# A change to a kernel

A Trainium2 kernel in raw Bass for eight cores. Each change is traced through the code before it is run; then its result is given, and at the end why.

## The inputs

From the reference program:

~~~python
D_MODEL = 1024
BATCH = 32
SEQ = 256
DEPTH = 4
DEC_BATCH = 2
DEC_SEQ = 2048
PAST_LEN = 256
GRID_W = 64
N_HEADS = 8
HEAD_DIM = 64
ATTN_WIDTH = N_HEADS * HEAD_DIM
CONV_WIDTH = D_MODEL // 2
CONV_K = 3
D_FF = 4 * D_MODEL
WIN_R = 8
WIN_C = 16
Q_BLOCK = 128
IN_COLS = 3 * ATTN_WIDTH + 3 * CONV_WIDTH + 2 * D_MODEL
SPLIT_POINTS = (ATTN_WIDTH, 2 * ATTN_WIDTH, 3 * ATTN_WIDTH,
                3 * ATTN_WIDTH + CONV_WIDTH, 3 * ATTN_WIDTH + 2 * CONV_WIDTH,
                3 * ATTN_WIDTH + 3 * CONV_WIDTH, 3 * ATTN_WIDTH + 3 * CONV_WIDTH + D_MODEL)
SCALE = HEAD_DIM ** -0.5
ALPHA = (2.0 * DEPTH) ** 0.25
BETA = (8.0 * DEPTH) ** -0.25
LN_EPS = 1e-5
def setup_inputs(seed: int = 0) -> dict:
    key = jax.random.key(seed)
    ks = jax.random.split(key, 32)
    n = jax.random.normal
    f32 = jnp.float32
    d = D_MODEL
    return {
        'x_prompt': n(ks[0], (BATCH, SEQ, d), f32),
        'x_sample': n(ks[1], (DEC_BATCH, DEC_SEQ, d), f32),
        'cache_k': n(ks[2], (DEC_BATCH, DEPTH, N_HEADS, PAST_LEN, HEAD_DIM), f32),
        'cache_v': n(ks[3], (DEC_BATCH, DEPTH, N_HEADS, PAST_LEN, HEAD_DIM), f32),
        'c': n(ks[4], (DEC_BATCH, d), f32),
        'c_ctx': n(ks[5], (d,), f32),
        'w_mod': n(ks[6], (DEPTH, d, 6 * d), f32) * (0.5 * d ** -0.5),
        'b_mod': n(ks[7], (DEPTH, 6 * d), f32) * 0.01,
        'w_in': n(ks[8], (DEPTH, d, IN_COLS), f32) * d ** -0.5,
        'rpb': n(ks[9], (DEPTH, N_HEADS, 2 * WIN_R - 1, 2 * WIN_C - 1), f32) * 0.5,
        'conv_w': n(ks[10], (DEPTH, CONV_K, CONV_WIDTH), f32) * CONV_K ** -0.5,
        'conv_b': n(ks[11], (DEPTH, CONV_WIDTH), f32) * 0.01,
        'w_attn_proj': n(ks[12], (DEPTH, ATTN_WIDTH, d), f32) * ATTN_WIDTH ** -0.5,
        'w_conv_proj': n(ks[13], (DEPTH, CONV_WIDTH, d), f32) * CONV_WIDTH ** -0.5,
        'w_o': n(ks[14], (DEPTH, d, d), f32) * (BETA * d ** -0.5),
        'ln1_g': 1.0 + 0.01 * n(ks[15], (DEPTH, d), f32),
        'ln1_b': 0.01 * n(ks[16], (DEPTH, d), f32),
        'w1': n(ks[17], (DEPTH, d, D_FF), f32) * d ** -0.5,
        'b1': 0.01 * n(ks[18], (DEPTH, D_FF), f32),
        'w2': n(ks[19], (DEPTH, D_FF, d), f32) * (BETA * D_FF ** -0.5),
        'b2': 0.01 * n(ks[20], (DEPTH, d), f32),
        'ln2_g': 1.0 + 0.01 * n(ks[21], (DEPTH, d), f32),
        'ln2_b': 0.01 * n(ks[22], (DEPTH, d), f32),
    }
~~~

## The kernel

This version passes the check below. Parts that the changes do not touch are left out, as marked.

~~~python
import numpy as np
from contextlib import ExitStack
import concourse.bass as bass
import concourse.mybir as mybir
from concourse.bass_utils import run_bass_kernel_spmd
F32 = mybir.dt.float32
BF16 = mybir.dt.bfloat16
AF = mybir.ActivationFunctionType
ALU = mybir.AluOpType
D = 1024
DEPTH = 4
H = 8
# ... lines 13 to 29 left out
TOP_ROWS = 18
JW = {0: (0, 2), 1: (0, 4), 2: (0, 6), 3: (0, 8), 4: (0, 8), 5: (2, 8), 6: (4, 8), 7: (6, 8)}
TO = {3: 0, 4: 8, 0: 16, 2: 18, 1: 24, 6: 28, 7: 32, 5: 34}
TO_EDGE = {4: 40, 5: 48}
NBLK = 56
QBLK = 14
UNITS = ("A0", "A1", "A2", "A3", "A4", "A5", "U0", "U1", "U2", "U3", "G0", "G1", "G2", "G3", "G4", "G5", "G6", "B0", "B1", "M0", "M1", "M2")
UNITS_OF = {"k": ("A0", "A1"), "v": ("A4", "A2"), "q": ("A3", "A5"), "u": ("A0", "A1"), "cg": ("A4", "A2"),
# ... lines 38 to 45 stand in the diff
        + tuple(f"x_in{t}" for t in range(5)) + tuple(f"spill{t}" for t in range(4))
        + tuple(f"stage{k}" for k in range(NSC)) + tuple("w_" + u for u in UNITS))
CO = {}
_at = 0
for _n, _w in (("bmod", 192), ("l1g", 32), ("l1b", 32), ("l2g", 32), ("l2b", 32), ("b1", 128), ("b2", 32), ("cw", 48),
               ("cb", 16), ("ctxb", 1), ("cond", 16), ("flag", 8)):
    CO[_n] = _at
    _at += _w
NCONST = _at
class Counts:
# ... lines 56 to 58 left out
    def sig(self, sem, *names, by=1):
        self.reached[sem] = self.reached.get(sem, 0) + by
# ... lines 61 to 63 left out
    def at(self, *name):
        if self.table is None:
            return self.sems["pe_out"], 1
        sem, value = self.table[name]
        return self.sems[sem], value
class Ring:
    def __init__(self, n):
        self.n, self.order, self.place = n, [], {}
    def take(self, *name):
        self.place[name] = len(self.order)
        self.order.append(name)
# ... lines 75 to 79 left out
class Places:
    def __init__(self):
        self.last, self.had, self.where = {}, {}, {}
        self.turn = 0
    def take(self, places, *name):
        self.where[name] = tuple(places)
        self.had[name] = [self.last[p] for p in places if p in self.last]
        for p in places:
            self.last[p] = name
    def rotate(self, *name):
        self.take((self.turn % 7,), *name)
# ... lines 91 to 97 left out
def tile_steps(l, t):
# ... lines 99 to 112 left out
    steps = []
    for g in groups:
# ... lines 115 to 129 left out
        steps.append((pieces, masks, off))
    return both + steps
def beats(l):
    steps = []
    for hp in range(4):
        for t in full_tiles(l):
            ts = tile_steps(l, t)
            for n, (pieces, masks, cols) in enumerate(ts):
                steps.append((hp, t, pieces, masks, cols, n == 0, n == len(ts) - 1))
    groups = [(kind, cc, t) for kind in ("u", "cg") for t, _ in z_tiles(l) for cc in range(4)]
    mods = list(range(4, 12)) if l == 0 else []
    units = []
    for n, w in enumerate(groups):
        if n < 4 * len(mods) and n % 4 == 3:
            units += [("mod", 0, mods[n // 4], 0), ("mod", 0, mods[n // 4], 1)]
        units += [w + (0,), w + (1,)]
    share = [3 if b >= 2 and steps[b - 2][5] else 1 for b in range(len(steps))]
    total, upto, between = sum(share), 0, []
    for b in range(len(steps)):
        between.append(units[upto * len(units) // total:(upto + share[b]) * len(units) // total])
        upto += share[b]
# ... lines 151 to 156 stand in the diff
def plan():
    bank, unit = Places(), Places()
    R = {"p": Ring(NPB), "pt": Ring(NPT), "sc": Ring(NSC)}
    for g in range(4):
        for kh in range(2):
            unit.take((("G0", "G1", "G2", "G3", "G4", "G5", "G6", "U3")[2 * g + kh],), "mod", 0, g, kh)
        bank.rotate("mod", 0, g)
    def use(l, w):
        for kh, u in enumerate(UNITS_OF[w]):
            unit.take((u,), w, l, kh)
# ... lines 167 to 169 left out
    def scratch(l, which, t):
        for n in ("mean", "rstd", "nmr"):
            R["sc"].take(n, l, which, t)
    def kv(l, t, n, norm):
        for i in range(4):
            bank.rotate("k", l, t, i)
            if t < 4:
                R["sc"].take("k", l, t, i)
        if norm is not None:
            sums(l - 1, 2, norm)
        for i in range(n // 128):
            bank.rotate("v", l, t, i)
            if t < 4:
                R["sc"].take("v", l, t, i)
        if norm is not None:
            scratch(l - 1, 2, norm)
    for l in range(DEPTH):
        tiles = full_tiles(l)
        last = tiles[-1]
# ... lines 189 to 200 left out
        steps, between = beats(l)
        nacc = 0
        for b in range(len(steps) + 3):
            if 3 <= b:
                hp, t, last_step = steps[b - 3][0], steps[b - 3][1], steps[b - 3][6]
                if last_step:
                    R["sc"].take("rden", l, hp, t)
            if b < len(steps):
                bank.take((0, 1) if b % 2 == 0 else (2, 3), "s", l, b)
                R["p"].take(l, b)
                for kind, i, j, half in between[b]:
                    if kind == "mod":
                        unit.take((("A3", "A5")[half],), "mod", 0, j, half)
                        if half == 0:
                            bank.take((7,), "mod", 0, j)
                    elif half == 0:
                        bank.take((7,), kind, l, i, j)
            if 2 <= b < len(steps) + 2:
                hp, t, first = steps[b - 2][0], steps[b - 2][1], steps[b - 2][5]
                if first:
                    bank.take((4 + 2 * (nacc % 2),), "acc", l, hp, t, 0)
                    bank.take((5,), "acc", l, hp, t, 1)
# ... lines 223 to 225 left out
        for half in range(2):
            for t in tiles:
                for ol in range(4):
                    bank.rotate("ga", l, t, half * 4 + ol)
                    R["pt"].take("ga", l, t, half * 4 + ol)
                    if half == 1:
                        R["sc"].take("conv", l, t, ol)
                        bank.rotate("bg", l, t, ol)
                    bank.rotate("ap", l, t, half * 4 + ol)
        for w in ("gc0", "cp0", "gc1", "cp1", "wo"):
            use(l, w)
        for half in range(2):
            for t in tiles:
                for ol in range(4):
                    bank.rotate("gc", l, t, half * 4 + ol)
                    R["pt"].take("gc", l, t, half * 4 + ol)
                    bank.rotate("cp", l, t, half * 4 + ol)
                    R["pt"].take("gconv", l, t, half * 4 + ol)
        for n, t in enumerate(tiles):
            for oc in range(8):
# ... lines 246 to 248 left out
                bank.rotate("wo", l, t, oc)
        def w1(g, t, norm=None):
            for fc in range(8):
                if norm is not None and fc == 4:
                    sums(l, 1, norm)
                    scratch(l, 1, norm)
                bank.rotate("w1", l, g, t, fc)
                R["pt"].take("w1", l, g, t, fc)
        items = mlp_items(l)
        for g in range(4):
            for n in range(4):
                unit.take((W1_UNITS[g % 2][n],), "w1", l, g, n)
            for n in range(4):
                unit.take((W2_UNITS[g % 2][n],), "w2", l, g, n)
        if l + 1 < DEPTH:
            use(l + 1, "k")
            use(l + 1, "v")
            use(l + 1, "q")
        def mod_half(k):
            m = mod_halves(l, k)
            if m:
                unit.take((MOD_UNITS[(2 * m[0] + m[1]) % 4],), "mod", l + 1, *m)
                if m[1] == 0:
                    bank.take((7,), "mod", l + 1, m[0])
        w1(*items[0], last)
        for k, (g, t) in enumerate(items):
            if k + 1 < len(items):
                w1(*items[k + 1])
            mod_half(2 * k)
            for oc in range(8):
                if g == 3 and t != tiles[0] and oc == 4:
                    sums(l, 2, tiles[tiles.index(t) - 1])
                    scratch(l, 2, tiles[tiles.index(t) - 1])
                bank.rotate("w2", l, g, t, oc)
            mod_half(2 * k + 1)
        if l + 1 == DEPTH:
            sums(l, 2, last)
            scratch(l, 2, last)
    return bank, unit, R
def emit(table):
    nc = bass.Bass("TRN2", target_bir_lowering=False)
    def din(name, shape, dt=F32):
        return nc.dram_tensor(name, list(shape), dt, kind="ExternalInput").ap()
    def dout(name, shape):
        return nc.dram_tensor(name, list(shape), F32, kind="ExternalOutput").ap()
# ... lines 294 to 304 left out
    w1_d = din("w1", [DEPTH, D, DFF])
    w2_d = din("w2", [DEPTH, DFF, D])
# ... lines 307 to 319 left out
    SCR = sb("SCR", [128, NSC * 512], F32)
# ... lines 321 to 352 left out
    sig, at = C.sig, C.at
    bank, unit, R = plan()
# ... lines 355 to 357 left out
    def wunit(*name):
        return PLACE[unit.where[name][0]].rearrange("p (k n) -> p k n", k=4)
    def wsem(*name):
        return "w_" + unit.where[name][0]
# ... lines 362 to 366 left out
    der = lambda kind, t, c: DER[:, kind, cond(t), c:c + 1]
# ... lines 368 to 370 left out
    def vslot(chunk):
        return (chunk - 2) % 17
# ... lines 373 to 381 left out
    def tensor_program(e):
# ... lines 383 to 385 left out
        def group(name, n, halves, lhs, rhs, part=None, chunks=None):
            if not part:
                claim(*name)
            nk = 4 * len(halves)
            for kc in range(nk) if part is None else range(4 * part, 4 * part + 4):
                w = wunit(*halves[kc // 4])[:, kc % 4, :]
# ... lines 392 to 395 left out
        def loaded(*halves):
            for w in halves:
                e.wait_ge(*at("w", *w))
        def mod_half_group(l, g, half):
            if half == 0:
                for kh in range(2):
                    e.wait_ge(*at("w", "mod", l, g, kh))
                claim("mod", l, g)
            for fl in (2 * half, 2 * half + 1):
                for kc in range(8):
                    mm = e.matmul(ps("mod", l, g)[:, 2 * fl:2 * fl + 2],
                                  lhsT=wunit("mod", l, g, kc // 4)[:, kc % 4, fl * 128:(fl + 1) * 128], rhs=SCB[:, kc, :],
                                  start=(kc == 0), stop=(kc == 7))
            if half:
                mm.then_inc(*sig("pe_out", ("w_read", "mod", l, g, 0), ("w_read", "mod", l, g, 1), ("psg", "mod", l, g)))
        def kv(l, t, n, last, norm):
# ... lines 412 to 417 left out
            for i in range(4):
                mm = group(("k", l, t, i), n, wk, lambda w, kc: w[:, i * 128:(i + 1) * 128], lambda w, kc: HM[:, kc, tok(t, n)],
                           chunks=("h", l, t) if t < 4 and i == 0 else None)
                mm.then_inc(*sig("pe_out", ("psg", "k", l, t, i), *([("w_read",) + w for w in wk] if last and i == 3 else [])))
# ... lines 422 to 425 left out
            for i in range(n // 128):
                mm = group(("v", l, t, i), 512, wv, lambda w, kc: HM[:, kc, TS[t] + i * 128:TS[t] + (i + 1) * 128], lambda w, kc: w)
                mm.then_inc(*sig("pe_out", ("psg", "v", l, t, i),
                                 *([("w_read",) + w for w in wv] if last and i == n // 128 - 1 else [])))
        def q_group(l, hp, t, last):
# ... lines 431 to 434 left out
            mm.then_inc(*sig("pe_out", ("psg", "q", l, hp, t), *([("w_read",) + w for w in wq] if last else [])))
        def z_group(kind, l, cc, t, n, half, first, last):
            wz = [(kind, l, 0), (kind, l, 1)]
            if first:
                loaded(*wz)
            mm = group((kind, l, cc, t), n, wz, lambda w, kc: w[:, cc * 128:(cc + 1) * 128], lambda w, kc: HM[:, kc, tok(t, n)],
                       half)
            if half:
                mm.then_inc(*sig("pe_out", ("psg", kind, l, cc, t), *([("w_read",) + w for w in wz] if last else [])))
        def attention(l):
            steps, between = beats(l)
            tiles = full_tiles(l)
            zt = z_tiles(l)
            e.wait_ge(*at("kctx", l))
# ... lines 449 to 460 stand in the diff
                    claim("s", l, b)
                    if first:
                        e.wait_ge(*at("q", l, hp, t))
                    pair = PS[b % 2]
                    for src, idx, q0, q1, off in pieces:
                        for h in range(2):
                            lo, hi = 64 * h, 64 * h + 64
                            if src == "k":
                                lhs = KT[lo:hi, hp, idx * 128:(idx + 1) * 128]
                            else:
                                lhs = KCX[lo:hi, hp, idx * 128:(idx + 1) * 128]
# ... lines 472 to 478 stand in the diff
                    prob = PB[R["p"].slot(l, b - 2)]
                    if first:
                        claim("acc", l, hp, t, 0)
                        claim("acc", l, hp, t, 1)
                    for n, (src, idx, q0, q1, off) in enumerate(pieces):
                        begin, end = first and n == 0, last and n == len(pieces) - 1
                        for part in range(2):
                            for h in range(2):
                                if part:
                                    lhs = ONES[:, 0:64]
                                elif src == "k":
                                    lhs = V[:, vslot(idx), hp, 128 * h:128 * h + 64]
                                else:
                                    lhs = VCX4[:, idx, hp, 128 * h:128 * h + 64]
                                mm = e.matmul(ps("acc", l, hp, t, part)[64 * h:64 * h + 64, q0:q1], lhsT=lhs,
                                              rhs=prob[:, h, off:off + q1 - q0], start=begin, stop=end)
                        if end:
# ... lines 496 to 503 stand in the diff
                for half in range(2):
                    wg = [(f"{gn}{half}", l, 0), (f"{gn}{half}", l, 1)]
                    wp = [(f"{pn}{half}", l, 0)]
                    wb = [("bg", l, 0), ("bg", l, 1)]
                    for t in tiles:
                        n = TN[t]
                        end = t == tiles[-1]
                        for ol in range(4):
                            oc = half * 4 + ol
# ... lines 513 to 516 left out
                            mm.then_inc(*sig("pe_out", ("psg", gn, l, t, oc),
                                             *([("w_read",) + w for w in wg] if end and ol == 3 else [])))
                            if rnd == 0 and half == 1:
# ... lines 520 to 523 left out
                                mm.then_inc(*sig("pe_out", ("psg", "bg", l, t, ol),
                                                 *([("w_read",) + w for w in wb] if end and ol == 3 else [])))
                            if t == 0 and ol == 0:
                                loaded(*wp)
                            if half == 0 and ol == 0:
# ... lines 529 to 531 left out
                            mm.then_inc(*sig("pe_out", ("psg", pn, l, t, oc), *([("proj", l, rnd)] if end and oc == 7 else []),
                                             *([("w_read",) + w for w in wp] if end and ol == 3 else [])))
        def wo(l, t, last, norm):
            ww = [[("wo", l, ch * 2 + kh) for kh in range(2)] for ch in range(2)]
# ... lines 536 to 538 left out
            for oc in range(8):
                if norm is not None and oc == 4:
                    ln_sums(l, 1, norm)
                mm = group(("wo", l, t, oc), TN[t], ww[oc // 4], lambda w, kc: w[:, (oc % 4) * 128:(oc % 4) * 128 + 128],
                           lambda w, kc: g1v(t, kc))
                mm.then_inc(*sig("pe_out", ("psg", "wo", l, t, oc), *([("wo", l, t)] if oc == 7 else []),
                                 *([("w_read",) + w for w in ww[0] + ww[1]] if last and oc == 7 else [])))
# ... lines 546 to 555 left out
        def w1(l, g, t, last, norm=None):
            ww = [[("w1", l, g, ch * 2 + kh) for kh in range(2)] for ch in range(2)]
            if t == 0:
                loaded(*ww[0], *ww[1])
            for fc in range(8):
                if norm is not None and fc == 4:
                    ln_sums(l, 1, norm)
                mm = group(("w1", l, g, t, fc), TN[t], ww[fc // 4], lambda w, kc: w[:, (fc % 4) * 128:(fc % 4) * 128 + 128],
                           lambda w, kc: HM[:, kc, tok(t)], chunks=("h2", l, t) if g == 0 and fc == 0 else None)
                mm.then_inc(*sig("pe_out", ("psg", "w1", l, g, t, fc),
                                 *([("w_read",) + w for w in ww[0] + ww[1]] if last and fc == 7 else [])))
        def w2(l, g, t, k, last, norm):
            ww = [[("w2", l, g, ch * 2 + kh) for kh in range(2)] for ch in range(2)]
# ... lines 569 to 571 left out
            for oc in range(8):
                if norm is not None and oc == 4:
                    ln_sums(l, 2, norm)
                mm = group(("w2", l, g, t, oc), TN[t], ww[oc // 4], lambda w, kc: w[:, (oc % 4) * 128:(oc % 4) * 128 + 128],
                           lambda w, kc: HID[k % 2][:, kc, 0:TN[t]])
                mm.then_inc(*sig("pe_out", ("psg", "w2", l, g, t, oc), *([("ff_read", l, k)] if oc == 7 else []),
                                 *([("w_read",) + w for w in ww[0] + ww[1]] if last and oc == 7 else [])))
        def mod_half(l, k):
            m = mod_halves(l, k)
            if m:
                mod_half_group(l + 1, *m)
        e.wait_ge(*at("cond"))
        e.wait_ge(*at("ones"))
        for g in range(4):
            mod_half_group(0, g, 0)
            mod_half_group(0, g, 1)
        for l in range(DEPTH):
            tiles = full_tiles(l)
            kvt = kv_tiles(l)
            for n, (t, nk) in enumerate(kvt):
                kv(l, t, nk, n == len(kvt) - 1, full_tiles(l - 1)[-1] if n == 0 and l else None)
            for hp in range(4):
                for t in tiles:
                    q_group(l, hp, t, hp == 3 and t == tiles[-1])
            attention(l)
            gates(l)
            for n, t in enumerate(tiles):
                wo(l, t, n == len(tiles) - 1, tiles[n - 1] if n else None)
            items = mlp_items(l)
            w1(l, 0, tiles[0], False, tiles[-1])
            for k, (g, t) in enumerate(items):
                if k + 1 < len(items):
                    w1(l, *items[k + 1], items[k + 1][1] == tiles[-1])
                mod_half(l, 2 * k)
                w2(l, g, t, k, t == tiles[-1], tiles[tiles.index(t) - 1] if g == 3 and t != tiles[0] else None)
                mod_half(l, 2 * k + 1)
        ln_sums(DEPTH - 1, 2, full_tiles(DEPTH - 1)[-1])
    def scalar_program(e):
        def staged(name, n):
            freed = R["sc"].before(*name)
            if freed:
                if freed[0] in "kv":
                    e.wait_ge(*at("stg_out", *freed))
                else:
# ... lines 616 to 618 left out
        def k_evict(l, t, i, n, last):
# ... lines 620 to 623 left out
            e.activation(out=KT[:, i, tok(t, n)], in_=ps(*name)[:, 0:n], func=AF.Identity).then_inc(
                *sig("act_out", ("psg_read",) + name, *([("k_in", l)] if last else [])))
        def v_evict(l, t, i, last):
# ... lines 627 to 633 left out
            e.activation(out=V[:, vslot(TS[t] // 128 + i), :, :].rearrange("p h (s f) -> p h s f", s=3)[:, :, 0:3:2, :],
                         in_=ps(*name).rearrange("p (h s f) -> p h s f", h=4, s=2), func=AF.Identity).then_inc(
                *sig("act_out", ("psg_read",) + name, *([("v_in", l)] if last else [])))
# ... lines 637 to 649 left out
        def attention(l):
            steps, between = beats(l)
            tiles = full_tiles(l)
            nb = len(steps)
# ... lines 654 to 658 left out
            starts = [b for b in range(nb) if steps[b][5] and steps[b][1] == 0] + [nb]
            for b in range(nb + 3):
                if b >= 3 and steps[b - 3][6]:
                    hp, t = steps[b - 3][0], steps[b - 3][1]
# ... lines 663 to 675 left out
                if b < nb:
                    hp, t, pieces, masks, cols, first, last = steps[b]
# ... lines 678 to 696 left out
        def gates(l):
            tiles = full_tiles(l)
            for rnd, gn in enumerate(("ga", "gc")):
                for half in range(2):
                    for t in tiles:
                        for ol in range(4):
                            oc = half * 4 + ol
# ... lines 704 to 710 left out
        def ybys(l, which, t, c):
            n = TN[t]
            e.wait_ge(*at("x_sum", l, which, t, c))
            if which == 1 and c == 0:
                e.wait_ge(*at("wo", l, t))
# ... lines 716 to 721 left out
        def rstd(l, which, t):
            n = TN[t]
            buf = sc("rstd", l, which, t)
            e.wait_ge(*at("var", l, which, t))
            e.activation(out=buf[:, 0:n], in_=buf[:, 0:n], func=AF.Ln, bias=EPSC[:, 0:1], scale=1.0).then_inc(
                *sig("act_out", ("var_ln", l, which, t)))
            e.wait_ge(*at("var_ln", l, which, t))
            e.activation(out=buf[:, 0:n], in_=buf[:, 0:n], func=AF.Exp, scale=-0.5).then_inc(
                *sig("act_out", ("rstd", l, which, t)))
        def modulated(l, which, t, c):
            k, names = (3, ("h2", l, t)) if which == 1 else (0, ("h", l + 1, t))
            if which == 2 and l + 1 == DEPTH:
                return
            e.wait_ge(*at("x_norm", l, which, t, c))
            e.activation(out=HM[:, c, tok(t)], in_=xt(t)[:, c, :], func=AF.Identity, bias=der(k + 1, t, c),
                         scale=der(k, t, c)).then_inc(*sig("act_out", names + (c,), names))
        def square(l, k, fc):
            g, t = mlp_items(l)[k]
            if fc == 0 and k >= 2:
                e.wait_ge(*at("ff_read", l, k - 2))
            e.wait_ge(*at("relu", l, g, t, fc))
            e.activation(out=HID[k % 2][:, fc, 0:TN[t]], in_=pt("w1", l, g, t, fc)[:, 0:TN[t]], func=AF.Square).then_inc(
                *sig("act_out", ("ff", l, g, t, fc), ("pt_read", "w1", l, g, t, fc)))
# ... lines 745 to 778 stand in the diff
            tiles = full_tiles(l)
            kvt = kv_tiles(l + 1) if l + 1 < DEPTH else ()
# ... lines 781 to 791 stand in the diff
        def kv_evict(l, n, c):
            kvt = kv_tiles(l)
            t, nk = kvt[n]
            end = n == len(kvt) - 1
            if c < 4:
                k_evict(l, t, c, nk, end and c == 3)
            elif c - 4 < nk // 128:
                v_evict(l, t, c - 4, end and c - 4 == nk // 128 - 1)
# ... lines 800 to 813 left out
    def vector_program(e):
        def mod_in(l, g):
            e.wait_ge(*at("psg", "mod", l, g))
            b0 = CO["bmod"] + l * 48 + g * 4
            e.tensor_tensor(out=MODV[:, l % 2, g * 4:g * 4 + 4, :], in0=ps("mod", l, g)[:, 0:8].rearrange("p (f k) -> p f k", k=2),
                            in1=CST[:, b0:b0 + 4].unsqueeze(2).to_broadcast([128, 4, 2]), op=ALU.add).then_inc(
                *sig("dve_out", ("modv", l, g), ("psg_read", "mod", l, g)))
# ... lines 821 to 857 left out
        def attention(l):
            steps, between = beats(l)
            tiles = full_tiles(l)
            zt = z_tiles(l)
            nb = len(steps)
            def evict_between(units):
                for kind, cc, zt_, half in units:
                    if kind == "mod":
                        if half:
                            mod_in(0, zt_)
                    elif half:
                        n = dict(zt)[zt_]
                        src = like_z(ps(kind, l, cc, zt_)[:, 0:n], zt_)
                        dst = zview(cc, zt_, 1, n)
                        e.wait_ge(*at("psg", kind, l, cc, zt_))
                        if kind == "u":
                            e.tensor_copy(out=dst, in_=src).then_inc(
                                *sig("dve_out", ("u", l, cc, zt_), ("psg_read", kind, l, cc, zt_)))
                        else:
                            e.wait_ge(*at("u", l, cc, zt_))
                            e.tensor_tensor(out=dst, in0=src, in1=dst, op=ALU.mult).then_inc(
                                *sig("dve_out", ("z", l), ("psg_read", kind, l, cc, zt_)))
# ... lines 880 to 884 left out
            for b in range(nb + 3):
                if b < nb:
                    evict_between(between[b])
                if b >= 3 and steps[b - 3][6]:
                    hp, t = steps[b - 3][0], steps[b - 3][1]
# ... lines 890 to 896 left out
                hp, t, pieces, masks, cols, first, last = steps[b]
# ... lines 898 to 937 left out
        def gates(l):
            tiles = full_tiles(l)
            for half in range(2):
                for t in tiles:
                    n = TN[t]
                    for ol in range(4):
                        oc = half * 4 + ol
                        if half == 1:
# ... lines 946 to 956 left out
            for half in range(2):
                for t in tiles:
                    n = TN[t]
                    for ol in range(4):
                        oc = half * 4 + ol
# ... lines 962 to 973 left out
        def residual(l, which, name, t, oc, kind, after=None):
# ... lines 975 to 977 left out
            e.scalar_tensor_tensor(out=xt(t)[:, oc, :], in0=ps(*name)[:, 0:TN[t]], scalar=der(kind, t, oc), in1=xt(t)[:, oc, :],
                                   op0=ALU.mult, op1=ALU.add).then_inc(
                *sig("dve_out", ("x_sum", l, which, t, oc), ("psg_read",) + name, ("x_acc",) + name))
        def ln_chain(l, which, t):
            n = TN[t]
            mean, var, sq = (sc(x, l, which, t)[:, 0:n] for x in ("mean", "rstd", "nmr"))
            for x in ("mean", "rstd", "nmr"):
                freed = R["sc"].before(x, l, which, t)
                if freed and freed[0] in "kv":
                    e.wait_ge(*at("stg_out", *freed))
            e.wait_ge(*at("psg", "sum", l, which, t))
            e.tensor_scalar_mul(out=mean, in0=ps("sum", l, which, t)[:, 0:n], scalar1=1.0 / D).then_inc(
                *sig("dve_out", ("mean", l, which, t), ("psg_read", "sum", l, which, t)))
            e.wait_ge(*at("mean", l, which, t))
            e.tensor_tensor(out=sq, in0=mean, in1=mean, op=ALU.mult).then_inc(*sig("dve_out", ("mean_sq", l, which, t)))
            e.wait_ge(*at("mean_sq", l, which, t))
            e.scalar_tensor_tensor(out=var, in0=ps("sq", l, which, t)[:, 0:n], scalar=1.0 / D, in1=sq, op0=ALU.mult,
                                   op1=ALU.subtract).then_inc(
                *sig("dve_out", ("var", l, which, t), ("psg_read", "sq", l, which, t)))
        def ln_shift(l, which, t):
            n = TN[t]
            mean, rs, nmr = (sc(x, l, which, t)[:, 0:n] for x in ("mean", "rstd", "nmr"))
            e.wait_ge(*at("rstd", l, which, t))
            e.scalar_tensor_tensor(out=nmr, in0=mean, scalar=-1.0, in1=rs, op0=ALU.mult, op1=ALU.mult).then_inc(
                *sig("dve_out", ("nmr", l, which, t), ("sc_read", "mean", l, which, t)))
        def ln_apply(l, which, t, c):
            n = TN[t]
            x = xt(t)[:, c, :]
            if c == 0:
                ln_shift(l, which, t)
            e.tensor_tensor(out=x, in0=x, in1=sc("rstd", l, which, t)[:, 0:n], op=ALU.mult).then_inc(
                *sig("dve_out", ("x_rstd", l, which, t, c), ("sc_read", "rstd", l, which, t)))
            e.wait_ge(*at("x_rstd", l, which, t, c))
            e.tensor_tensor(out=x, in0=x, in1=sc("nmr", l, which, t)[:, 0:n], op=ALU.add).then_inc(
                *sig("dve_out", ("x_norm", l, which, t, c), ("sc_read", "nmr", l, which, t)))
        def relu(l, g, t, fc):
            freed = R["pt"].before("w1", l, g, t, fc)
            if freed:
                e.wait_ge(*at("pt_read", *freed))
            e.wait_ge(*at("psg", "w1", l, g, t, fc))
            e.tensor_scalar(out=pt("w1", l, g, t, fc)[:, 0:TN[t]], in0=ps("w1", l, g, t, fc)[:, 0:TN[t]],
                            scalar1=cst("b1", l * 32 + g * 8 + fc), scalar2=0.0, op0=ALU.add, op1=ALU.max).then_inc(
                *sig("dve_out", ("relu", l, g, t, fc), ("psg_read", "w1", l, g, t, fc)))
        def mod_turn(l, k):
            m = mod_halves(l, k)
            if m and m[1]:
                mod_in(l + 1, m[0])
        def mlp(l):
# ... lines 1026 to 1065 stand in the diff
            for c in range(8):
                ln_apply(l, 2, tiles[-1], c)
        e.memset(ONES[:, :], 1.0).then_inc(*sig("dve_out"))
        e.memset(EPSC[:, :], EPS_P).then_inc(*sig("dve_out", ("ones",)))
        e.wait_ge(*at("const"))
        for g in range(4):
            mod_in(0, g)
        derive_next(0)
# ... lines 1074 to 1088 left out
    def gpsimd_program(e):
        def load(wd, l, r0, c0, *name):
            for freed in unit.had[name]:
                e.wait_ge(*at("w_read", *freed))
            e.dma_start(out=wunit(*name), in_=wd[l, r0:r0 + 512, c0:c0 + 512].rearrange("(k p) n -> p k n", p=128)).then_inc(
# ... lines 1094 to 1101 left out
        def affine(l, which, t):
            if which == 2 and t == 4:
                return
            for c in range(8):
                if which == 1:
                    g, b, after = cst("l1g", l * 8 + c), der(6, t, c), ("h2", l, t, c)
                else:
                    g, b = cst("l2g", l * 8 + c), cst("l2b", l * 8 + c)
                    after = ("h", l + 1, t, c) if l + 1 < DEPTH else ("x_norm", l, 2, t, c)
                e.wait_ge(*at(*after))
                e.tensor_scalar(out=xt(t)[:, c, :], in0=xt(t)[:, c, :], scalar1=g, scalar2=b, op0=ALU.mult, op1=ALU.add).then_inc(
                    *sig("pool_out", ("x_next", l, which, t, c)))
        def load_mod(l, g, kh):
            load(wmod_d, l, kh * 512, g * 512, "mod", l, g, kh)
        def mod_half(l, k):
            m = mod_halves(l, k)
            if m:
                load_mod(l + 1, *m)
# ... lines 1120 to 1128 left out
        for l in range(DEPTH):
# ... lines 1130 to 1147 left out
            for ch in range(2):
                for kh in range(2):
                    load(wo_d, l, kh * 512, ch * 512, "wo", l, ch * 2 + kh)
            items = mlp_items(l)
            def load_w1(g):
                for ch in range(2):
                    for kh in range(2):
                        load(w1_d, l, kh * 512, g * 1024 + ch * 512, "w1", l, g, ch * 2 + kh)
            def load_w2(g):
                for ch in range(2):
                    for kh in range(2):
# ... lines 1159 to 1175 stand in the diff
                    load_w2(2)
                if k == 4 * nt - 3:
# ... lines 1178 to 1184 stand in the diff
            for t in tiles:
                affine(l, 2, t)
    def sync_program(e):
        def kv_out(l, t):
            for w in "kv":
                for i in range(4 if w == "k" else TN[t] // 128):
                    k = R["sc"].slot(w, l, t, i)
                    e.wait_ge(*at("stg", w, l, t, i))
# ... lines 1193 to 1250 left out
        for k in range(NSC):
            last = [n for n in R["sc"].order if R["sc"].slot(*n) == k and n[0] in "kv"][-1]
            e.wait_ge(*at("stg_out", *last))
    with nc.Block() as block:
        @block.tensor
        def _(e):
            tensor_program(e)
        @block.scalar
        def _(e):
            scalar_program(e)
        @block.vector
        def _(e):
            vector_program(e)
        @block.gpsimd
        def _(e):
            gpsimd_program(e)
        @block.sync
# ... lines 1268 to 1290 left out
    for c, (j0, j1), at, base in places:
# ... lines 1292 to 1312 left out
def kernel(x_prompt, x_sample, cache_k, cache_v, c, c_ctx, w_mod, b_mod, w_in, rpb, conv_w, conv_b,
           w_attn_proj, w_conv_proj, w_o, ln1_g, ln1_b, w1, b1, w2, b2, ln2_g, ln2_b):
# ... lines 1315 to 1317 left out
    shared = {"w_mod": f(w_mod), "w_in": f(w_in), "w_attn_proj": f(w_attn_proj), "w_conv_proj": f(w_conv_proj),
              "w_o": f(w_o), "w1": f(w1), "w2": f(w2)}
    tabs = {r: _mask_table(r, rpb) for r in ("top", "bottom", "prompt")}
    in_maps = []
    for core in range(NCORES):
# ... lines 1323 to 1355 left out
        m = dict(shared)
# ... lines 1357 to 1359 left out
    if _HOOK.get("in_maps_only"):
# ... lines 1361 to 1365 left out
    R = res.results
# ... lines 1367 to 1376 left out
    for core in range(NCORES):
# ... lines 1378 to 1389 left out
~~~

## The check

Each version is built for the chip and then run in the instruction-level simulator with its race detector on. The run must end, and the outputs must be finite and agree with the reference within bounds. A version can fail by a data race, a semaphore race, a deadlock, NaN or inf, wrong values, a read of memory that it has not written, or a refusal by the build. The simulator fills memory that was never written with NaN and refuses most reads of bytes that still belong to an earlier tile.

## Change 1, to the kernel above

~~~diff
--- before.py
+++ after.py
@@ -38,8 +38,8 @@
             "ga0": ("A0", "A1"), "bg": ("A4", "A2"), "ap0": ("A3",), "ga1": ("B0", "B1"), "ap1": ("A5",),
             "gc0": ("A0", "A1"), "cp0": ("A3",), "gc1": ("A4", "A2"), "cp1": ("A5",), "wo": ("U0", "U1", "U2", "U3")}
 W1_UNITS = (("A0", "A1", "A4", "A2"), ("U2", "U3", "G0", "G1"))
-MOD_UNITS = ("G6", "M0", "M1", "M2")
-MOD_AT = 3
+MOD_UNITS = ("M1", "M2", "G6", "M0")
+MOD_AT = 4
 W2_UNITS = (("A3", "A5", "U0", "U1"), ("G2", "G3", "G4", "G5"))
 NPB, NPT, NSC = 5, 6, 6
 SEMS = (("pe_out", "act_out", "dve_out", "pool_out", "const_in", "kv_x_in", "kctx_in", "vctx_in", "mask0", "mask1", "y_out")
@@ -151,6 +151,20 @@
     return steps, between
 def mlp_items(l):
     return [(g, t) for g in range(4) for t in full_tiles(l)]
+def norm_blocks(nt):
+    blocks = [("wo", n) for n in range(2, nt)] + [("w1", 0), ("w1", 1)]
+    for k in range(nt - 1):
+        blocks += [("w2", k), ("w1", k + 2)]
+    halves = [(j, 4 * h) for j in range(nt) for h in range(2)]
+    out = {blocks[0]: halves[0:2]}
+    for b, h in zip(blocks[1:], halves[2:]):
+        out[b] = [h]
+    return out
+def norm_chunks(nt, block, c):
+    halves = norm_blocks(nt).get(block, [])
+    if len(halves) == 2:
+        return [(halves[c // 4][0], halves[c // 4][1] + c % 4)]
+    return [(j, c0 + c) for j, c0 in halves if c < 4]
 def mod_halves(l, k):
     j = k - MOD_AT
     return (j // 2, j % 2) if l + 1 < DEPTH and 0 <= j < 24 else None
@@ -449,12 +463,6 @@
             e.wait_ge(*at("vctx", l))
             e.wait_ge(*at("k_in", l))
             e.wait_ge(*at("v_in", l))
-            def dense(units):
-                for kind, i, j, half in units:
-                    if kind == "mod":
-                        mod_half_group(0, j, half)
-                    else:
-                        z_group(kind, l, i, j, dict(zt)[j], half, i == 0 and j == 0 and half == 0, i == 3 and j == zt[-1][0])
             for b in range(len(steps) + 2):
                 if b < len(steps):
                     hp, t, pieces, masks, cols, first, last = steps[b]
@@ -472,7 +480,11 @@
                             mm = e.matmul(pair[:, 512 * h + off:512 * h + off + q1 - q0], lhsT=lhs,
                                           rhs=QA[lo:hi, hp, TS[t] + q0:TS[t] + q1], start=True, stop=True)
                     mm.then_inc(*sig("pe_out", ("psg", "s", l, b)))
-                    dense(between[b][:1])
+                    for kind, i, j, half in between[b]:
+                        if kind == "mod":
+                            mod_half_group(0, j, half)
+                        else:
+                            z_group(kind, l, i, j, dict(zt)[j], half, i == 0 and j == 0 and half == 0, i == 3 and j == zt[-1][0])
                 if b >= 2:
                     hp, t, pieces, masks, cols, first, last = steps[b - 2]
                     e.wait_ge(*at("p", l, b - 2))
@@ -496,8 +508,6 @@
                             mm.then_inc(*sig("pe_out", ("psg", "acc", l, hp, t), ("p_read", l, b - 2), ("pv", l)))
                     if not last:
                         mm.then_inc(*sig("pe_out", ("p_read", l, b - 2)))
-                if b < len(steps):
-                    dense(between[b][1:])
         def gates(l):
             tiles = full_tiles(l)
             for rnd, (gn, pn) in enumerate((("ga", "ap"), ("gc", "cp"))):
@@ -745,34 +755,39 @@
         def mlp(l):
             tiles = full_tiles(l)
             nt = len(tiles)
+            items = mlp_items(l)
+            def norm_beside(block, c):
+                for j, chunk in norm_chunks(nt, block, c):
+                    modulated(l, 1, tiles[j], chunk)
             for n, t in enumerate(tiles):
                 for c in range(8):
                     ybys(l, 1, t, c)
-                    if n >= 2:
-                        modulated(l, 1, tiles[n - 2], c)
+                    norm_beside(("wo", n), c)
                 if n:
                     rstd(l, 1, tiles[n - 1])
             for c in range(8):
                 square(l, 0, c)
-                modulated(l, 1, tiles[nt - 2], c)
+                norm_beside(("w1", 0), c)
             rstd(l, 1, tiles[-1])
             for c in range(8):
                 square(l, 1, c)
-                modulated(l, 1, tiles[-1], c)
-            items = mlp_items(l)
+                norm_beside(("w1", 1), c)
             for k, (g, t) in enumerate(items):
                 n = tiles.index(t)
                 end = k + 1 == len(items)
                 if not end and k >= 1:
                     for c in range(8):
                         square(l, k + 1, c)
-                        if g == 3 and n >= 2:
+                        norm_beside(("w1", k + 1), c)
+                        if g == 3 and n >= 2 and c < 4:
                             modulated(l, 2, tiles[n - 2], c)
+                for c in range(8):
+                    norm_beside(("w2", k), c)
                 if g == 3:
                     for c in range(8):
                         ybys(l, 2, t, c)
-                        if n >= 2 and end:
-                            modulated(l, 2, tiles[n - 2], c)
+                        if n >= 2 and c < 4:
+                            modulated(l, 2, tiles[n - 2], c if end else 4 + c)
                     if n:
                         rstd(l, 2, tiles[n - 1])
         def ln_tail(l):
@@ -781,11 +796,13 @@
             for n in range(max(2, len(kvt))):
                 if n == 1:
                     rstd(l, 2, tiles[-1])
-                for c in range(10):
+                for c in range(12):
+                    if n == 0 and c < 4:
+                        modulated(l, 2, tiles[-3], 4 + c)
                     if c < 8 and n < len(kvt):
                         kv_evict(l + 1, n, c)
-                    if c >= 2 and n < 2:
-                        modulated(l, 2, tiles[len(tiles) - 2 + n], c - 2)
+                    if c >= 4 and n < 2:
+                        modulated(l, 2, tiles[len(tiles) - 2 + n], c - 4)
                 if n < min(4, len(kvt)):
                     load_em(l + 1, 0, 2 * n)
                     load_em(l + 1, 0, 2 * n + 1)
@@ -1026,40 +1043,47 @@
             tiles = full_tiles(l)
             nt = len(tiles)
             items = mlp_items(l)
+            def norm_beside(block, c):
+                for j, chunk in norm_chunks(nt, block, c):
+                    ln_apply(l, 1, tiles[j], chunk)
             for n, t in enumerate(tiles):
                 e.wait_ge(*at("x_back", l, t))
                 for c in range(8):
                     residual(l, 1, ("wo", l, t, c), t, c, 2)
-                    if n >= 2:
-                        ln_apply(l, 1, tiles[n - 2], c)
+                    norm_beside(("wo", n), c)
                     if n and c == 5:
                         ln_chain(l, 1, tiles[n - 1])
             for c in range(8):
                 relu(l, *items[0], c)
-                ln_apply(l, 1, tiles[nt - 2], c)
+                norm_beside(("w1", 0), c)
                 if c == 5:
                     ln_chain(l, 1, tiles[-1])
             for c in range(8):
                 relu(l, *items[1], c)
-                ln_apply(l, 1, tiles[-1], c)
+                norm_beside(("w1", 1), c)
             for k, (g, t) in enumerate(items):
                 n = tiles.index(t)
-                if k + 1 < len(items) and k >= 1:
+                end = k + 1 == len(items)
+                if not end and k >= 1:
                     for c in range(8):
                         relu(l, *items[k + 1], c)
-                        if g == 3 and n >= 2:
+                        norm_beside(("w1", k + 1), c)
+                        if c == 3:
+                            mod_turn(l, 2 * k - 1)
+                        if g == 3 and n >= 2 and c < 4:
                             ln_apply(l, 2, tiles[n - 2], c)
                 for oc in range(8):
                     after = ("x_next", l, 1, t, oc) if g == 0 else ("x_acc", "w2", l, g - 1, t, oc)
                     residual(l, 2, ("w2", l, g, t, oc), t, oc, 5, after)
-                    if oc == 3:
-                        mod_turn(l, 2 * k)
-                    if g == 3 and n >= 2 and k + 1 == len(items):
-                        ln_apply(l, 2, tiles[n - 2], oc)
+                    norm_beside(("w2", k), oc)
+                    if g == 3 and n >= 2 and oc < 4:
+                        ln_apply(l, 2, tiles[n - 2], oc if end else 4 + oc)
                     if g == 3 and n and oc == 5:
                         ln_chain(l, 2, tiles[n - 1])
                 if g == 3 and n == 0 and l + 1 < DEPTH:
                     derive_next(l + 1)
+            for c in range(4, 8):
+                ln_apply(l, 2, tiles[nt - 3], c)
             for c in range(8):
                 ln_apply(l, 2, tiles[nt - 2], c)
             ln_chain(l, 2, tiles[-1])
@@ -1159,17 +1183,21 @@
                         load(w2_d, l, g * 1024 + kh * 512, ch * 512, "w2", l, g, ch * 2 + kh)
             load_w1(0)
             nt = len(tiles)
-            for t in tiles[:nt - 2]:
-                affine(l, 1, t)
+            affine(l, 1, tiles[0])
             load_w2(0)
-            affine(l, 1, tiles[nt - 2])
+            affine(l, 1, tiles[1])
             e.wait_ge(*at("psg", "sq", l, 1, tiles[-1]))
             load_w1(1)
             load_w2(1)
             if l + 1 < DEPTH:
                 load_ctx(l + 1)
+            for t in tiles[2:-1]:
+                affine(l, 1, t)
+            e.wait_ge(*at("h2", l, tiles[-1], 7))
+            for k in range(-4, 0):
+                mod_half(l, k + 5)
             affine(l, 1, tiles[-1])
-            for k in range(-3, 2 * len(items)):
+            for k in range(2 * len(items)):
                 if k == 2 * nt - 3:
                     load_w1(2)
                 if k == 2 * nt - 1:
@@ -1178,7 +1206,7 @@
                     load_w1(3)
                 if k == 4 * nt - 1:
                     load_w2(3)
-                mod_half(l, k + 4)
+                mod_half(l, k + 5)
             if l + 1 < DEPTH:
                 for w in ("k", "v", "q"):
                     load_in(l + 1, w)
~~~

### Trace

**Step 1, the hunks.**
- Constants: `MOD_UNITS` is permuted and `MOD_AT` goes from 3 to 4 (weight units, bank 7).
- `norm_blocks`/`norm_chunks`: new table that spreads LN1 normalisation in half tiles over the wo/w1/w2 blocks.
- Tensor attention: `dense` is removed, and all of `between[b]` is issued before the `p` wait.
- Scalar `mlp` and `ln_tail`: `modulated` is moved to the new blocks, and LN2 is split into halves.
- Vector `mlp`: `ln_apply` is moved the same way, and `mod_turn(l, 2 * k - 1)` moves into the relu block.
- Gpsimd: the `affine` order changes, a wait on `h2` of the last tile is new, and mod loads run at `k + 5`.
- Buffers involved: the `SCR` ring (NSC = 6), x tiles, HM, bank 7, and units G6 and M0 to M2.

**Step 2, mod phase.** `j = k - 4`, so half 1 falls on odd indices. PE runs `mod_half(2k-1)` after w2 of item k-1, then w1 of item k+1. The vector engine calls `mod_turn(l, 2 * k - 1)` after `relu(..., 3)` of item k+1, so its producer is already issued. The last index is 27, so k = 14. With four tiles the last non-end item is 14, so it is reached. PE's next half 0, `mod_half(2k)`, claims bank 7 after w1 of item k+1, and the vector read needs nothing later than that. No cycle.

**Step 3, mod loads on gpsimd.** The pre-loop `mod_half(k + 5)` for k = -4..-1 gives indices 1..4, so it loads only j = 0. Loop k = 0 loads j = 1. PE first needs both at index 4 (item 2, after w1 of item 3). In loop k the load of j = k+1 reuses the unit of j = k-3, read by PE index k+2 at the latest. PE at an even index i needs loop i-4, whose waits reach index i-3 at most, as do loop i-5's. `load_w1(2)` in loop 2nt-3 waits for w1 of item nt-1, issued at PE item nt-2. No cycle.

**Step 4, attention.** The units of `between[b]` now all precede the PV matmuls. They use bank 7 and keep their own order, and the plan takes bank 7 in that order. The vector engine runs `evict_between(between[b])` at the head of its step b, before its later work for that step. Scores for b are issued before the units, so the softmax does not wait on them. Some of vector's lines here are left out. Nothing printed opposes the order.

**Step 5, the norm table.** Take nt = 5. Tile 4 is a full tile of some layer, since `affine` has `if which == 2 and t == 4: return`; the body of `full_tiles` is left out. Tile 0 comes first (`if t == 0: loaded(...)`). The blocks are wo2, wo3, wo4, w1-0, w1-1, w2-0, w1-2, w2-1, w1-3 and on. The halves land thus:
- wo2: tile 0, all eight chunks.
- wo3: tile 1 chunks 0–3; wo4: tile 1 chunks 4–7.
- w1-0: tile 2 chunks 0–3; w1-1: tile 2 chunks 4–7.
- w2-0 and w1-2: tile 3.
- w2-1 and w1-3: tile 4.

Each tile is complete before PE's w1 of that item: tile 2 before w1-2, tile 3 before w1-3, tile 4 before w1-4. The `h2` dependencies therefore build no cycle. Gpsimd's wait for `("h2", l, tiles[-1], 7)` ends in w1-3, before PE's mod index 4.

**Step 6, how long must scratch live?** `scratch` takes three slots per tile, `mean`, `rstd`, `nmr`, and NSC = 6. No other `sc` take is printed between consecutive tiles of LN1 (the wo lines that take the middle ones are left out). So tiles j and j+2 share slots. `ln_chain` waits on the earlier owner only `if freed and freed[0] in "kv"`. For an LN owner it adds no such wait, so the earlier tile's last chunk must precede the chain in the vector engine's own order.
- Chain of tile 2 at wo3, c = 5: takes tile 0's slots; tile 0 ended in wo2.
- Chain of tile 3 at wo4, c = 5: takes tile 1's slots; its last chunk 7 is applied at wo4, c = 3. This closes by two trips.
- Chain of tile 4 at w1-0, c = 5: takes tile 2's slots. At that point only chunks 0–3 of tile 2 are applied. Chunks 4–7 are applied in w1-1, c = 0..3.

So the chain overwrites `mean`, `nmr` (as `sq`) and `rstd` (as `var`) while tile 2 still needs the latter two.

**Step 7, is that also unordered?** ACT runs `rstd(l, 1, tiles[-1])` after its eight squares of item 0. It waits for `var` of tile 4, then writes Ln and Exp in place into that `rstd` slot. The vector engine, after the chain, issues relu 6 and 7, then relu of item 1, c = 0, then `ln_apply(l, 1, tiles[2], 4)`, which reads `sc("rstd", l, 1, 2)`, the same bytes. `ln_apply` waits on rstd only for c == 0, through `ln_shift`, so not here.

Could relu order it? With NPT = 6, item 1 chunk 0 is ring position 8 relative to item 0, so it waits on `pt_read` of item 0 chunk 2. Chunks 1 to 3 wait on chunks 3 to 5. All these squares precede ACT's `rstd`. `psg` of w1-1 follows PE's `ln_sums` and h2 of tile 1, neither after ACT's two writes. In the other direction, ACT's write waits only on `var` and `var_ln`, not on the vector reads. Engines run independently unless a semaphore joins them, as the Trainium skill's architecture page says. The ACT writes and the vector reads are unordered.

The values are wrong as well: `nmr` for chunks 4–7 holds tile 4's mean squared.

**Step 8, four tiles.** Halves: wo2 has tile 0, wo3 and w1-0 have tile 1, w1-1 and w2-0 tile 2, w1-2 and w2-1 tile 3. The last chain at w1-0, c = 5 replaces tile 1, whose chunk 7 is applied at c = 3. Such layers are clean; the fault belongs to five tiles.

**Step 9, LN2.** Tile n-2 has chunks 0–3 in the relu block and 4–7 at oc < 4, before a chain at oc = 5 that reuses tile n-3. At the end, tile nt-3 gets chunks 4–7 before `ln_chain(l, 2, tiles[-1])`. ACT's `ln_tail` takes tiles[-3] chunks 4–7 first, in the vector order. This closes.

**Step 10, forecast.** One fault was found: the tile 4 statistics reuse tile 2's scratch one block too early in a five-tile layer. The race detector should meet the unordered ACT write and vector read on the `rstd` slot before any output is compared; wrong values are the second form. The remaining doubt is the left-out `full_tiles`.

Verdict before the run: it fails with a data race (chance of passing: 7 in 100).

### Result

The version failed with a data race.

~~~text
RaceCondition: Single-core race (core 0)
READ(SCR) without proper synchronization with prior op WRITE(SCR) which is Activation instruction #447, but this READ is only synchronized with Activation instructions through #439.
Prior Instruction I-27085 : ACT Activation out=[dt.float32@SCR_set+2560:[[3072, 128], [1, 192]]] in=[dt.float32@SCR_set+2560:[[3072, 128], [1, 192]], dt.float32@EPSC_set:[[1, 128], [1, 1]], 1, 0] func=ActivationFunctionType.Ln  update:S[s_act_out]++1
Current Instruction I-32952 : DVE TensorTensor out=[dt.float32@X_set+10240:[[15872, 128], [1, 512]]] in=[dt.float32@X_set+10240:[[15872, 128], [1, 512]], dt.float32@SCR_set+2560:[[3072, 128], [1, 512]]] op=AluOpType.mult  update:S[s_dve_out]++1
~~~

## Trying a fix

Steps 6 and 7 found it: Activation #447 is tile 4's 192-column Ln; the DVE read is tile 2 chunk 4 (X offset 10240), synchronized through #439, square 2 of item 0. Tile 2 must finish before `ln_chain(l, 1, tiles[-1])`, so `norm_blocks` gives wo3 both halves of tile 1.

~~~diff
--- before.py
+++ after.py
@@ -157,6 +157,7 @@
         blocks += [("w2", k), ("w1", k + 2)]
     halves = [(j, 4 * h) for j in range(nt) for h in range(2)]
-    out = {blocks[0]: halves[0:2]}
-    for b, h in zip(blocks[1:], halves[2:]):
+    m = max(1, nt - 3)
+    out = {b: halves[2 * i:2 * i + 2] for i, b in enumerate(blocks[:m])}
+    for b, h in zip(blocks[m:], halves[2 * m:]):
         out[b] = [h]
     return out
~~~

With five tiles, tile 2 falls in wo4 and w1-0, ending at c = 3 before the chain at c = 5. Tiles 3 and 4 start in w1-1 and w1-2, after their `rstd`, and end in w2-0 and w2-1. Both engines share the table; four tiles keep their old placement. No buffer grows. The remaining risk is a hidden fault in the later mod phase, since `derive_next` is left out; a pass is likely. Chance of passing: 83 in 100.

The patched version failed with a data race.

~~~text
RaceCondition: Single-core race (core 0)
READ(SCR) without proper synchronization with prior op WRITE(SCR) which is DVE instruction #1658, but this READ is only synchronized with DVE instructions through #1654.
Prior Instruction I-35826 : DVE TensorScalarPtr out=[dt.float32@SCR_set:[[3072, 128], [1, 512]]] in=[dt.float32@PS0_set:[[1024, 128], [1, 512]], 0.0009765625] op0=AluOpType.mult reverse0=False op1=AluOpType.bypass reverse1=False apply_transpose=False is_tensor_scalar_addr=False is_scalar_tensor_tensor=False is_tensor_tensor_scan=False negate_second_output=False  update:S[s_dve_out]++1
Current Instruction I-13942 :  PE Matmult out=[dt.float32@PS3_set+516:[[1024, 128], [1, 2]]] in=[dt.bfloat16@SCB_set+8:[[16, 128], [1, 2]], dt.bfloat16@SCR_set+256:[[6144, 128], [1, 128]]] start_tensor_calc=False stop_tensor_calc=False tile_size=(128, 128) tile_position=(0, 0) 
~~~

### A second try, on top of the first

The first fault is gone; another shows. The PE read comes from `mod_half_group`: SCB offset 8 is `kc` 4, PS3+516 is `fl` 2, so half 1; SCR as bf16 is likely unit M0, which odd j uses for `kh` 1. DVE #1658 is the mean of `ln_chain`, 512 columns, scale 1/1024, into slot 0, the same bytes. In a likely four-tile layer LN2's first chain runs at k = 13, oc = 5; `MOD_AT = 4` puts j = 11 half 1 at index 27, after w2 and its sums. Index 26 precedes them, so the sums' `psg` orders the write after the read. A repair can restore this: `MOD_AT` 3, `mod_turn(l, 2 * k)` in the residuals. Tile 4's LN1 now ends in w2-1, before index 3.

~~~diff
--- before.py
+++ after.py
@@ -40,5 +40,5 @@
 W1_UNITS = (("A0", "A1", "A4", "A2"), ("U2", "U3", "G0", "G1"))
 MOD_UNITS = ("M1", "M2", "G6", "M0")
-MOD_AT = 4
+MOD_AT = 3
 W2_UNITS = (("A3", "A5", "U0", "U1"), ("G2", "G3", "G4", "G5"))
 NPB, NPT, NSC = 5, 6, 6
@@ -1070,6 +1070,4 @@
                         relu(l, *items[k + 1], c)
                         norm_beside(("w1", k + 1), c)
-                        if c == 3:
-                            mod_turn(l, 2 * k - 1)
                         if g == 3 and n >= 2 and c < 4:
                             ln_apply(l, 2, tiles[n - 2], c)
@@ -1077,4 +1075,6 @@
                     after = ("x_next", l, 1, t, oc) if g == 0 else ("x_acc", "w2", l, g - 1, t, oc)
                     residual(l, 2, ("w2", l, g, t, oc), t, oc, 5, after)
+                    if oc == 3:
+                        mod_turn(l, 2 * k)
                     norm_beside(("w2", k), oc)
                     if g == 3 and n >= 2 and oc < 4:
~~~

The last mod read falls at index 26, before the w2 sums of item 13, so the chain's wait orders it. Gpsimd's pre-loop loads cover indices 3 and 4; its wait for the last `h2` chunk ends in w2-1, which PE issues before index 3. Later loads reuse units read by index i-3 at most. The new risk is a cycle at index 3 through left-out lines or another hidden scratch overlap; a pass is likely. Chance of passing: 86 in 100.

The patched version passed the check.

The pass bears out both causes and shows that `MOD_AT` 3 is compatible with the new table; the patched version was not run on a chip. The patch cures both faults by placement. It gives up the later mod phase and one spread-out half tile: wo3 takes all of tile 1. The four-tile layer and the address of M0 were inferred from left-out lines. No run tested the moved `mod_turn` alone.

## Why change 1 failed

In a ring of six with three slots per tile, a chain takes the slots of the tile two before it, so that tile's last chunk must precede the chain. `ln_chain` waits only for "kv" owners. Before the change, tile 2 was normalised wholly in wo4, a block earlier than that chain.

A second rule covers the same memory. A mod weight unit that lies in `SCR` must have been read for the last time before an LN2 chain writes on its bytes. Bank 7 and the unit waits order weights against weights, not against this scratch. Before the change the last mod group preceded the sums on PE, and the chain waits for those sums; the later phase removed that order.

A chip would compute wrong values from the first fault too: DVE's own `mean_sq` overwrites tile 2's `nmr` in columns 0–191 on every schedule (from the code; not run).

The trace in hindsight. The forecast of a data race was right, and steps 6 and 7 decided it. It counted one fault, but the first try's run showed a second.

Step 2 checked the new mod phase for cycles, and step 3 checked unit reuse among weights. Neither compared the last mod read with LN2's scratch writes. Step 9 checked LN2's slots against older tiles alone, and step 8's "Such layers are clean" holds only for LN1's slot reuse: the second race likely falls in a four-tile layer.

Step 7 overstates one thing: "`nmr` for chunks 4–7 holds tile 4's mean squared" is true only of columns 0–191, since the chain writes `[:, 0:n]` with n = 192; the other columns still hold tile 2's value.

Steps 5 and 6 rested on the left-out body of `full_tiles` and on unseen wo lines. The 192-wide write against a 512-wide read on one slot settles the reuse and supports the five-tile layer.

The patched version uses the early end of tile 4's LN1: gpsimd's wait on its last `h2` chunk now ends in w2-1, which PE issues before index 3.

To carry over. When work is deferred to a later block, check for each tile count that a scratch ring's next owner starts only after the old tile's last chunk, especially where the reuse guard exempts that kind of owner. Then check every other user of the same bytes, such as weight units laid over the scratch, against its first and last write.
